# A change to a kernel

A Trainium2 kernel in Tile. Each change is traced through the code before it is run; then its result is given, and at the end why.

## The inputs

From the reference program:

~~~python
D_MODEL = 1024
BATCH = 1
SEQ = 256
DEPTH = 1
A_HEADS = 8
A_HEAD_DIM = 64
A_WIDTH = A_HEADS * A_HEAD_DIM
MOBA_BLOCK = 256
MOBA_TOPK = 3
MOBA_Q_CHUNK = 32
B_HEADS = 8
B_NOPE = 64
B_ROPE = 32
B_V = 64
B_WIDTH = B_HEADS * B_V
Q_LORA = 256
KV_LORA = 128
MLA_Q_BLOCK = 128
PEER_HEADS = 8
PEER_NKEYS = 128
PEER_EXPERTS = PEER_NKEYS * PEER_NKEYS
PEER_HALF = 128
PEER_QDIM = 2 * PEER_HALF
PEER_TOPK = 16
PEER_TOKEN_CHUNK = 128
ROPE_THETA = 10000.0
RMS_EPS = 1e-6
IN_WIDTHS = (A_WIDTH, A_WIDTH, A_WIDTH, Q_LORA, KV_LORA, B_ROPE, D_MODEL, D_MODEL)
IN_TOTAL = 3 * A_WIDTH + Q_LORA + KV_LORA + B_ROPE + 2 * D_MODEL
kernel_name = "hybrid_moba_mla_peer_block"
_drawn_inputs = setup_inputs
def setup_inputs(seed: int = 0) -> dict:
    key = jax.random.key(seed)
    ks = jax.random.split(key, 20)
    f32 = jnp.float32
    L = DEPTH
    def nrm(k, shape, scale):
        return jax.random.normal(k, shape, f32) * scale
    def gain(k, shape):
        return 1.0 + 0.02 * jax.random.normal(k, shape, f32)
    x = jax.random.normal(ks[0], (BATCH, SEQ, D_MODEL), f32)
    positions = jnp.broadcast_to(jnp.arange(SEQ, dtype=jnp.int32), (BATCH, SEQ))
    return {
        "x": x,
        "positions": positions,
        "mix_norm_g": gain(ks[1], (L, D_MODEL)),
        "w_in": nrm(ks[2], (L, D_MODEL, IN_TOTAL), D_MODEL ** -0.5),
        "q_norm_g": gain(ks[3], (L, Q_LORA)),
        "w_q_up": nrm(ks[4], (L, Q_LORA, B_HEADS * (B_NOPE + B_ROPE)), Q_LORA ** -0.5),
        "kv_norm_g": gain(ks[5], (L, KV_LORA)),
        "w_kv_up": nrm(ks[6], (L, KV_LORA, B_HEADS * (B_NOPE + B_V)), KV_LORA ** -0.5),
        "w_branch_a": nrm(ks[7], (L, A_WIDTH, D_MODEL), A_WIDTH ** -0.5),
        "w_branch_b": nrm(ks[8], (L, B_WIDTH, D_MODEL), B_WIDTH ** -0.5),
        "w_out": nrm(ks[9], (L, D_MODEL, D_MODEL), D_MODEL ** -0.5),
        "ffn_norm_g": gain(ks[10], (L, D_MODEL)),
        "w_peer_query": nrm(ks[11], (L, D_MODEL, PEER_HEADS * PEER_QDIM), D_MODEL ** -0.5),
        "peer_sub_keys_1": nrm(ks[12], (L, PEER_HEADS, PEER_NKEYS, PEER_HALF), PEER_HALF ** -0.5),
        "peer_sub_keys_2": nrm(ks[13], (L, PEER_HEADS, PEER_NKEYS, PEER_HALF), PEER_HALF ** -0.5),
        "peer_expert_u": nrm(ks[14], (L, PEER_EXPERTS, D_MODEL), D_MODEL ** -0.5),
        "peer_expert_v": nrm(ks[15], (L, PEER_EXPERTS, D_MODEL), (PEER_HEADS * PEER_TOPK) ** -0.5),
        "final_norm_g": gain(ks[16], (D_MODEL,)),
    }
def setup_inputs(seed=0):
    import zlib
    import numpy as np
    out = dict(_drawn_inputs(seed))
    spreads = {}
    factors = {'mix_norm_g': 8.0,
     'q_norm_g': 8.0,
     'kv_norm_g': 8.0,
     'ffn_norm_g': 45.906,
     'final_norm_g': 8.203}
    for name, (base, spread) in spreads.items():
        noise = np.random.default_rng([zlib.crc32(name.encode()), seed]).standard_normal(out[name].shape)
        drawn = base * np.exp(spread * noise) if base else spread * noise
        out[name] = __import__('jax').numpy.asarray(drawn.astype(out[name].dtype))
    for name, factor in factors.items():
        out[name] = (out[name] * factor).astype(out[name].dtype)
    return out
~~~

## The kernel

This version passes the check below.

~~~python
import math
from contextlib import ExitStack
import ml_dtypes
import numpy as np
import concourse.bass as bass
import concourse.tile as tile
from concourse import mybir
from concourse._compat import with_exitstack
F32 = mybir.dt.float32
F32R = mybir.dt.float32r
BF = mybir.dt.bfloat16
U32 = mybir.dt.uint32
I32 = mybir.dt.int32
AF = mybir.ActivationFunctionType
OP = mybir.AluOpType
AX = mybir.AxisListType
P = 128
T = 256
NT = 2
D = 1024
ND = 8
H = 8
EPS = 1e-6
NEG = -1.0e30
NA = 7
NCAND = 16 + 8 * NA + 8
CHUNKS = (416, 512, 512, 512, 512, 512, 512, 512)
SCALE_A = 1.0 / math.sqrt(64)
SCALE_B = 1.0 / math.sqrt(96)
NZ = 8
NB = 2
NP = 8
C_ID, C_FREQ, C_W = 0, 128, 176
B_ID, B_MASK, B_I16, B_IOTA, B_W = 0, 128, 384, 640, 1664
@with_exitstack
def block_kernel(ctx, tc, consts, constb, pos, x, g_mix, g_ffn, g_fin, w_in, g_q, w_qup, g_kv, w_kvup,
                 w_ba, w_bb, w_out, w_pq, keys, exp_u, exp_v, out):
    nc = tc.nc
    V, S, G, PE = nc.vector, nc.scalar, nc.gpsimd, nc.tensor
    ctx.enter_context(tc.manual_schedule())
    per = ctx.enter_context(tc.tile_pool(name="per", bufs=1))
    wp = ctx.enter_context(tc.tile_pool(name="wp", bufs=4))
    ps = ctx.enter_context(tc.tile_pool(name="ps", bufs=1, space=bass.MemoryType.PSUM))
    dram = ctx.enter_context(tc.tile_pool(name="dram", bufs=1, space=bass.MemoryType.DRAM))
    def acc():
        return ps.tile([P, 512], F32, name="acc", tag="acc", bufs=4)
    def sct():
        return ps.tile([P, 512], F32, name="sc", tag="sc", bufs=2)
    def trt():
        return ps.tile([P, 512], F32, name="tr", tag="tr", bufs=2)
    units = []
    def add(ap, w):
        units.append((ap, w))
        return len(units) - 1
    def flat_units(t, off, n, w):
        return [add(t[:, off + u * w: off + (u + 1) * w], w) for u in range(n)]
    def chunk_units(c):
        return flat_units(w_in, sum(CHUNKS[:c]) * 8, 4, 2 * CHUNKS[c])
    U_C = {c: chunk_units(c) for c in range(3)}
    U_QUP = flat_units(w_qup, 0, 2, 768)
    U_KVUP = flat_units(w_kvup, 0, 1, 1024)
    for c in range(3, 8):
        U_C[c] = chunk_units(c)
    U_BA = [flat_units(w_ba, 2048 * hf, 2, 1024) for hf in range(2)]
    U_BB = [flat_units(w_bb, 2048 * hf, 2, 1024) for hf in range(2)]
    U_OUT = {}
    for dq in range(2):
        for hf in range(2):
            for u in range(2):
                k = 4 * hf + 2 * dq + u
                U_OUT[hf, 2 * dq + u] = add(w_out[:, 1024 * k:1024 * (k + 1)], 1024)
    U_Q, U_U, U_V = {}, {}, {}
    def add_q(h):
        for c in range(2 * h, 2 * h + 2):
            units.append((w_pq[c * P:(c + 1) * P, :], 1024))
            U_Q[c] = len(units) - 1
    def add_u(j):
        units.append((exp_u[j], 1024))
        U_U[j] = len(units) - 1
    for h in range(H):
        add_q(h)
    for j in range(P):
        add_u(j)
    for j in range(P):
        units.append((exp_v[:, j, :], 1024))
        U_V[j] = len(units) - 1
    lo_eng = {i: True for c in range(4, 8) for i in U_C[c]}
    lo_eng.update({i: True for hf in range(2) for i in U_BA[hf]})
    lo_eng.update({U_Q[i]: True for i in range(16)})
    lo_eng.update({U_U[j]: True for j in range(NP)})
    raw, split = {}, {}
    state = {"dma": 0, "split": 0, "end": len(units)}
    def emit_dma():
        i = state["dma"]
        if i >= state["end"]:
            return
        ap, w = units[i]
        raw[i] = wp.tile([P, 1024], F32, name="raw")
        nc.sync.dma_start(raw[i][:, :w], ap)
        state["dma"] += 1
    def emit_split(later=None):
        i = state["split"]
        if i >= state["end"]:
            return
        while state["dma"] <= min(i + 3, state["end"] - 1):
            emit_dma()
        ap, w = units[i]
        r = raw.pop(i)
        hi = wp.tile([P, 1024], F32R, name="hi")
        lo = wp.tile([P, 1024], F32R, name="lo")
        S.activation(hi[:, :w], r[:, :w], AF.Copy)
        e = G if lo_eng.get(i) else V
        def lower():
            e.tensor_tensor(lo[:, :w], r[:, :w], hi[:, :w].bitcast(F32), op=OP.subtract)
        if later is None:
            lower()
        else:
            later.append(lower)
        split[i] = (hi, lo)
        state["split"] += 1
    def wget(i, ahead=2):
        while state["split"] <= min(i + ahead, state["end"] - 1):
            emit_split()
        return split.pop(i)
    def mm3(o, sh, sl, mh, ml, start, stop):
        PE.matmul(o, sh, mh, start=start, stop=False)
        PE.matmul(o, sh, ml, start=False, stop=False)
        PE.matmul(o, sl, mh, start=False, stop=stop)
    ident = per.tile([P, P], F32, name="ident")
    c16 = per.tile([P, B_IOTA - B_I16], BF, name="c16")
    i16b = c16.rearrange("p (a k) -> p a k", a=16)
    iota = per.tile([P, P, NB], BF, name="iota")
    small = per.tile([P, 64], F32, name="small")
    nc.gpsimd.memset(small[:, 63:64], -0.5)
    h2 = per.tile([P, ND, 2, T], F32R, name="h2")
    h2h, h2l = h2[:, :, 0], h2[:, :, 1]
    x2d = dram.tile([T, D], F32, name="x2d")
    gd = dram.tile([P * P * P, 1], F32, name="gd")
    gld = dram.tile([P, P, P], F32, name="gld")
    p1 = ExitStack()
    pb = p1.enter_context(tc.tile_pool(name="pb", bufs=1))
    def n4(name):
        return pb.tile([P, 1024], F32, name=name, tag="n4", bufs=8)
    def t8(name):
        return pb.tile([P, 8, T], F32R, name=name, tag="t8", bufs=4)
    zero = pb.tile([P, 512], F32, name="zero")
    nc.gpsimd.memset(zero, 0.0)
    ones = pb.tile([P, P], F32, name="ones")
    nc.gpsimd.memset(ones, 1.0)
    xt = [n4("x0"), n4("x1")]
    gr, g0 = n4("gr"), n4("g0")
    V.memset(gr, 0.0)
    nc.scalar.dma_start(g0[0:1, :], g_mix)
    nc.scalar.dma_start(ident, consts[:, C_ID:C_ID + P])
    freq = pb.tile([P, 48], F32, name="freq")
    nc.scalar.dma_start(freq, consts[:, C_FREQ:C_FREQ + 48])
    for hf in range(2):
        cs = slice(hf * 512, (hf + 1) * 512)
        for t in range(NT):
            nc.sync.dma_start(xt[t][:, cs], x[t * P:(t + 1) * P, cs])
        for _ in range(2):
            emit_dma()
    zb = zero.bitcast(BF)
    def idle(n):
        o = sct()
        for _ in range(n):
            PE.matmul(o, zb[:, :P], zb[:, :512], start=True, stop=True)
    idle(5)
    gbp = [acc(), acc()]
    def spread(hf):
        cs = slice(hf * 512, (hf + 1) * 512)
        PE.matmul(gbp[hf], ones, gr[:, cs], start=True, stop=True)
    V.tensor_copy(gr[0:1, :512], g0[0:1, :512])
    V.tensor_copy(gr[0:1, 512:], g0[0:1, 512:])
    spread(0)
    idle(2)
    posi = pb.tile([P, 16], I32, name="posi")[:, :NT]
    nc.gpsimd.dma_start(posi, pos)
    gqb = pb.tile([P, 384], F32, name="gqb")
    cb = pb.tile([P, B_I16], BF, name="cb")
    identb = cb[:, B_ID:B_ID + P]
    maskb = cb[:, B_MASK:B_MASK + 2 * P]
    def late_constants():
        nc.gpsimd.dma_start(c16, constb[:, B_I16:B_IOTA])
        nc.gpsimd.dma_start(cb, constb[:, :B_I16])
    tok = small[:, 44:45]
    tokw = pb.tile([P, P], F32, name="tokw")
    zq = [0]
    def clear_gates():
        if zq[0] < NZ:
            w = P * P // NZ
            dst = gd[zq[0] * P * w:(zq[0] + 1) * P * w, :].rearrange("(p a c) o -> p a (c o)", p=P, c=512)
            nc.scalar.dma_start(dst, zero[:, None, :].to_broadcast([P, w // 512, 512]))
            zq[0] += 1
    def rsqrt_mean(ss, n):
        G.tensor_scalar(ss, ss, 1.0 / n, EPS, op0=OP.mult, op1=OP.add)
        G.tensor_tensor(ss, ss, small[:, 63:64], op=OP.pow)
    def quad_T(src, dh, dl, t, b0, nb=4, scale=None, ps_=trt, diag=None):
        tr = ps_()
        for b in range(nb):
            bs = slice(b * P, (b + 1) * P)
            if diag is None:
                PE.transpose(tr[:, bs], src[:, bs], ident)
            else:
                PE.matmul(tr[:, bs], src[:, bs], diag, start=True, stop=True)
        tv = tr[:, :nb * P].rearrange("p (b n) -> p b n", b=nb)
        dst = (slice(None), slice(b0, b0 + nb), slice(t * P, (t + 1) * P))
        if scale is None:
            S.activation(dh[dst], tv, AF.Copy)
            V.tensor_tensor(dl[dst], tv, dh[dst].bitcast(F32), op=OP.subtract)
        else:
            S.activation(dh[dst], tv, AF.Copy, scale=scale)
            V.scalar_tensor_tensor(dl[dst], tv, scale, dh[dst].bitcast(F32), op0=OP.mult, op1=OP.subtract)
    hTh, hTl = t8("hTh"), t8("hTl")
    xg = [n4("xg") for _ in range(NT)]
    def gain_mul(t, hf):
        cs = slice(hf * 512, (hf + 1) * 512)
        V.tensor_tensor(xg[t][:, cs], xt[t][:, cs], gbp[hf], op=OP.mult)
    def x_T(t, hf):
        quad_T(xg[t][:, hf * 512:(hf + 1) * 512], hTh, hTl, t, 4 * hf)
    rs1 = [small[:, t:t + 1] for t in range(NT)]
    def row_scales():
        for t in range(NT):
            junk = n4("junk")
            S.activation(junk, xt[t], AF.Square, accum_out=rs1[t])
            rsqrt_mean(rs1[t], D)
    nstep = [0]
    def step(ids, u, nd, w, th, tl, tiles, before=None, ahead=2):
        nstep[0] += 1
        if nstep[0] > 4 and nstep[0] % 4 == 0:
            clear_gates()
        hi, lo = wget(ids[u], ahead)
        for low in range(2):
            for t in range(NT):
                if before and not low:
                    before(t)
                sl = slice(t * P, (t + 1) * P)
                o = tiles[t][:, :w]
                for k in range(2):
                    db, ws = 2 * u + k, slice(k * w, (k + 1) * w)
                    if low:
                        PE.matmul(o, th[:, db, sl], lo[:, ws], start=False, stop=db == nd - 1)
                    else:
                        PE.matmul(o, th[:, db, sl], hi[:, ws], start=db == 0, stop=False)
                        PE.matmul(o, tl[:, db, sl], hi[:, ws], start=False, stop=False)
    def chunk(c, between=()):
        tiles = [acc(), acc()]
        for u in range(4):
            step(U_C[c], u, ND, CHUNKS[c], hTh, hTl, tiles)
            if u < len(between):
                between[u]()
        return tiles
    def first_chunk():
        tiles = [acc(), acc()]
        gain_mul(0, 0)
        gain_mul(1, 0)
        x_T(0, 0)
        emit_split()
        x_T(1, 0)
        spread(1)
        step(U_C[0], 0, ND, CHUNKS[0], hTh, hTl, tiles, ahead=1)
        gain_mul(0, 1)
        gain_mul(1, 1)
        emit_split()
        step(U_C[0], 1, ND, CHUNKS[0], hTh, hTl, tiles, ahead=0, before=lambda t: t and x_T(0, 1))
        x_T(1, 1)
        step(U_C[0], 2, ND, CHUNKS[0], hTh, hTl, tiles, ahead=1)
        nc.sync.dma_start(gqb[:, :256], g_q.to_broadcast([P, 256]))
        nc.sync.dma_start(gqb[:, 256:], g_kv.to_broadcast([P, 128]))
        step(U_C[0], 3, ND, CHUNKS[0], hTh, hTl, tiles)
        row_scales()
        late_constants()
        emit_split()
        return tiles
    def rope(dst, src, cs, sn, nh, half):
        tc_ = pb.tile([P, 512], F32, name="rc", tag="rc", bufs=2)
        ts_ = pb.tile([P, 512], F32, name="rs", tag="rs", bufs=2)
        w = nh * 2 * half
        sh = [P, nh, 2, half]
        s4 = src.rearrange("p h (z f) -> p h z f", z=2)
        V.tensor_tensor(tc_[:, :w].rearrange("p (h z f) -> p h z f", h=nh, z=2), s4,
                        cs[:, None, None, :].to_broadcast(sh), op=OP.mult)
        V.tensor_tensor(ts_[:, :w].rearrange("p (h z f) -> p h z f", h=nh, z=2), s4,
                        sn[:, None, None, :].to_broadcast(sh), op=OP.mult)
        c3 = tc_[:, :w].rearrange("p (h z) -> p h z", h=nh)
        s3 = ts_[:, :w].rearrange("p (h z) -> p h z", h=nh)
        G.tensor_tensor(dst[:, :, :half], c3[:, :, :half], s3[:, :, half:], op=OP.subtract)
        G.tensor_tensor(dst[:, :, half:], c3[:, :, half:], s3[:, :, :half], op=OP.add)
    posf = pb.tile([P, 32], F32, name="posf")[:, :NT]
    G.tensor_copy(posf, posi)
    ang = pb.tile([P, NT, 48], F32, name="ang")
    kk = pb.tile([P, NT, 48], F32, name="kk")
    kc = pb.tile([P, NT, 48], F32, name="kc")
    arg = pb.tile([P, 2, NT, 48], F32, name="arg")
    trig = pb.tile([P, 2, NT, 48], F32, name="trig")
    trs = pb.tile([P, 2, NT, 32], F32, name="trs")
    def token_numbers():
        V.scalar_tensor_tensor(tokw.rearrange("p (a k) -> p a k", a=8), i16b[:, :8], 16.0,
                               i16b.rearrange("p k a -> p a k")[:, :8], op0=OP.mult, op1=OP.add)
        V.tensor_copy(iota, tokw[:, :, None].to_broadcast([P, P, NB]))
        V.tensor_tensor(tokw, ident, tokw, op=OP.mult)
        V.tensor_reduce(tok, tokw, AX.X, OP.add)
    def angles():
        for t in range(NT):
            G.tensor_scalar(ang[:, t], freq, posf[:, t:t + 1], None, op0=OP.mult)
        MAGIC = 1.5 * 2.0 ** 23
        C1 = 6.28125
        C2 = float(np.float32(np.round((2 * math.pi - C1) * 2 ** 20) / 2 ** 20))
        C3 = 2 * math.pi - C1 - C2
        for w in range(2):
            G.tensor_scalar(kk, ang, 1.0 / (2 * math.pi), 0.25 if w == 0 else 0.0, op0=OP.mult, op1=OP.add)
            G.tensor_scalar(kk, kk, MAGIC, None, op0=OP.add)
            G.tensor_scalar(kk, kk, MAGIC, None, op0=OP.subtract)
            a = arg[:, w]
            for c, prev in ((C1, ang), (C2, a), (C3, a)):
                G.tensor_scalar(kc, kk, -c, None, op0=OP.mult)
                G.tensor_tensor(a, kc, prev, op=OP.add)
            if w == 0:
                G.tensor_scalar(a, a, math.pi / 2, None, op0=OP.add)
            G.tensor_scalar(a, a, 3.1415925, -3.1415925, op0=OP.min, op1=OP.max)
    def sines():
        S.activation(trig, arg, AF.Sin)
        for t in range(NT):
            V.tensor_scalar(trs[:, :, t], trig[:, :, t, :32], rs1[t], None, op0=OP.mult)
    angles()
    lat = first_chunk()
    sines()
    cTh = pb.tile([P, 3, T], F32R, name="cTh")
    cTl = pb.tile([P, 3, T], F32R, name="cTl")
    kpe = pb.tile([P, NT, 32], F32, name="kpe")
    cn = [n4("cn"), n4("cn")]
    def latent_sums(t):
        c = cn[t]
        S.activation(c[:, :416], lat[t][:, :416], AF.Copy, scale=rs1[t])
        for k, (a, b) in enumerate(((0, 256), (256, 384))):
            ss = small[:, 4 + 2 * t + k:5 + 2 * t + k]
            S.activation(c[:, 512 + a:512 + b], c[:, a:b], AF.Square, accum_out=ss)
            rsqrt_mean(ss, b - a)
    def latent_norm(t):
        c = cn[t]
        for k, (a, b) in enumerate(((0, 256), (256, 384))):
            ss = small[:, 4 + 2 * t + k:5 + 2 * t + k]
            V.scalar_tensor_tensor(c[:, 512 + a:512 + b], c[:, a:b], ss, gqb[:, a:b], op0=OP.mult, op1=OP.mult)
        rope(kpe[:, t:t + 1, :], c[:, None, 384:416], trig[:, 0, t, 32:48], trig[:, 1, t, 32:48], 1, 16)
    for t in range(NT):
        latent_sums(t)
    qk_n = [n4("qk"), n4("qk")]
    qaT = pb.tile([P, 4, T], F32, name="qaT", tag="t4", bufs=4)
    kaT = pb.tile([P, 4, T], F32, name="kaT", tag="t4", bufs=4)
    def qa_evac(tiles, which):
        for t in range(NT):
            rope(qk_n[t][:, which * 512:(which + 1) * 512].rearrange("p (h z) -> p h z", h=H),
                 tiles[t].rearrange("p (h z) -> p h z", h=H), trs[:, 0, t], trs[:, 1, t], H, 32)
    def qa_T(which, dst):
        for t in range(NT):
            tr = trt()
            for b in range(4):
                PE.transpose(tr[:, b * P:(b + 1) * P],
                             qk_n[t][:, which * 512 + b * P:which * 512 + (b + 1) * P], ident)
            S.activation(dst[:, :, t * P:(t + 1) * P], tr.rearrange("p (b n) -> p b n", b=4), AF.Copy)
    qps = chunk(1, (lambda: latent_norm(0), lambda: latent_norm(1)))
    qa_evac(qps, 0)
    for t in range(NT):
        quad_T(cn[t][:, 512:], cTh, cTl, t, 0, nb=3)
    kps = chunk(2, (token_numbers,))
    qa_evac(kps, 1)
    qa_T(0, qaT)
    qb_n = [n4("qb"), n4("qb")]
    kb_n = [n4("kb"), n4("kb")]
    vb = [pb.tile([P, 512], F32, name="vb", tag="v", bufs=4) for _ in range(NT)]
    va = [pb.tile([P, 512], F32, name="va", tag="v", bufs=4) for _ in range(NT)]
    for hf in range(2):
        tiles = [acc(), acc()]
        hi, lo = wget(U_QUP[hf])
        for t in range(NT):
            sl = slice(t * P, (t + 1) * P)
            for b in range(2):
                bs = slice(b * 384, (b + 1) * 384)
                mm3(tiles[t][:, :384], cTh[:, b, sl], cTl[:, b, sl], hi[:, bs], lo[:, bs], b == 0, b == 1)
        for t in range(NT):
            src = tiles[t][:, :384].rearrange("p (h z) -> p h z", h=4)
            dst = qb_n[t][:, hf * 384:(hf + 1) * 384].rearrange("p (h z) -> p h z", h=4)
            S.activation(dst[:, :, :64], src[:, :, :64], AF.Copy)
            rope(dst[:, :, 64:], src[:, :, 64:], trig[:, 0, t, 32:48], trig[:, 1, t, 32:48], 4, 16)
    hi, lo = wget(U_KVUP[0])
    for hf in range(2):
        for t in range(NT):
            sl = slice(t * P, (t + 1) * P)
            kd = kb_n[t][:, :768].rearrange("p (h z) -> p h z", h=H)
            ku = acc()
            cs = slice(hf * 512, (hf + 1) * 512)
            mm3(ku, cTh[:, 2, sl], cTl[:, 2, sl], hi[:, cs], lo[:, cs], True, True)
            kv = ku.rearrange("p (h z) -> p h z", h=4)
            S.activation(kd[:, 4 * hf:4 * hf + 4, :64], kv[:, :, :64], AF.Copy)
            V.tensor_copy(vb[t][:, hf * 256:(hf + 1) * 256].rearrange("p (h z) -> p h z", h=4), kv[:, :, 64:])
            if hf == 0:
                G.tensor_copy(kd[:, :, 64:], kpe[:, t:t + 1, :].to_broadcast([P, H, 32]))
    vps = chunk(3)
    qa_T(1, kaT)
    for t in range(NT):
        S.activation(va[t], vps[t], AF.Copy, scale=rs1[t])
    qbT = t8("qbT")
    kbT = t8("kbT")
    def mla_T(src, dst, t, hf):
        tr = acc()
        for b in range(4):
            h = 4 * hf + b
            PE.transpose(tr[:96, b * P:(b + 1) * P], src[t][:, h * 96:(h + 1) * 96], ident)
        V.tensor_copy(dst.bitcast(F32)[:96, 4 * hf:4 * hf + 4, t * P:(t + 1) * P],
                      tr[:96].rearrange("p (b n) -> p b n", b=4))
    mla_steps = [(s, d, t, hf) for s, d in ((qb_n, qbT), (kb_n, kbT)) for t in range(NT) for hf in range(2)]
    ya = pb.tile([P, NT, 512], F32, name="ya", tag="y", bufs=2)
    yb = pb.tile([P, NT, 512], F32, name="yb", tag="y", bufs=2)
    heads = []
    for h in range(H):
        r = slice((h % 2) * 64, (h % 2) * 64 + 64)
        heads.append((qaT[r, h // 2, :], kaT[r, h // 2, :], va, h, SCALE_A, ya))
    for h in range(H):
        heads.append((qbT.bitcast(F32)[:96, h, :], kbT.bitcast(F32)[:96, h, :], vb, h, SCALE_B, yb))
    live = {}
    def att_a(i):
        q, k, v, h, sc, y = heads[i]
        s = sct()
        PE.matmul(s[:, :256], q[:, 128:], k, start=True, stop=False, skip_group_check=True)
        PE.matmul(s[:, 256:384], q[:, :128], k[:, :128], start=False, stop=False, skip_group_check=True)
        PE.matmul(s[:, 128:384], identb, maskb, start=False, stop=True, skip_group_check=True)
        st = pb.tile([P, 16], F32, name="st", tag="st", bufs=4)
        V.tensor_reduce(st[:, 0:1], s[:, 256:384], AX.X, OP.max)
        V.tensor_reduce(st[:, 1:2], s[:, :256], AX.X, OP.max)
        V.tensor_scalar(st[:, 2:4], st[:, 0:2], -sc, None, op0=OP.mult)
        p = pb.tile([P, 384], F32, name="p", tag="p", bufs=2)
        S.activation(p[:, :128], s[:, 256:384], AF.Exp, bias=st[:, 2:3], scale=sc, accum_out=st[:, 4:5])
        S.activation(p[:, 128:], s[:, :256], AF.Exp, bias=st[:, 3:4], scale=sc, accum_out=st[:, 5:6])
        live[i] = (p, st)
    def att_b(i):
        p, st = live[i]
        tr = trt()
        for b in range(3):
            PE.transpose(tr[:, b * P:(b + 1) * P], p[:, b * P:(b + 1) * P], ident)
        pt = pb.tile([P, 384], F32, name="pt", tag="pt", bufs=2)
        V.tensor_copy(pt, tr[:, :384])
        live[i] = (pt, st, tr)
    def att_c(i):
        q, k, v, h, sc, y = heads[i]
        pt, st, tr = live.pop(i)
        hs = slice(h * 64, (h + 1) * 64)
        PE.matmul(tr[:, 384:448], pt[:, :128], v[0][:, hs], start=True, stop=True)
        PE.matmul(tr[:, 448:512], pt[:, 128:256], v[0][:, hs], start=True, stop=False)
        PE.matmul(tr[:, 448:512], pt[:, 256:384], v[1][:, hs], start=False, stop=True)
        V.reciprocal(st[:, 6:8], st[:, 4:6])
        V.tensor_tensor(y[:, :, hs], tr[:, 384:512].rearrange("p (t z) -> p t z", t=2),
                        st[:, 6:8, None].to_broadcast([P, 2, 64]), op=OP.mult)
    tg = [[pb.tile([P, 1024], F32, name=f"tg{g}{t}") for t in range(NT)] for g in range(2)]
    rsh = small[:, 12:14]
    V.tensor_scalar(rsh, small[:, 0:2], 0.5, None, op0=OP.mult)
    yT = {}
    def y_T(y, g, t):
        if t == 0:
            yT[g] = [pb.tile([P, 4, T], F32R, name=f"yT{g}{k}", tag="t4", bufs=4) for k in range(2)]
        quad_T(y[:, t], yT[g][0], yT[g][1], t, 0, ps_=acc)
    def gate_gen(c):
        tiles = [acc(), acc()]
        for u in range(4):
            step(U_C[4 + c], u, ND, 512, hTh, hTl, tiles)
            if u == 3:
                for t in range(NT):
                    S.activation(tg[c // 2][t][:, (c % 2) * 512:(c % 2 + 1) * 512], tiles[t], AF.Tanh,
                                 scale=rsh[:, t:t + 1])
            yield
    def branch_gen(g, hf):
        tiles = [acc(), acc()]
        cs = slice(hf * 512, (hf + 1) * 512)
        for u in range(2):
            step((U_BA, U_BB)[g][hf], u, 4, 512, yT[g][0], yT[g][1], tiles)
            if u == 1:
                for t in range(NT):
                    V.scalar_tensor_tensor(tg[g][t][:, cs], tg[g][t][:, cs], 1.0, tiles[t], op0=OP.add, op1=OP.mult)
                    if g == 1:
                        V.tensor_tensor(tg[1][t][:, cs], tg[1][t][:, cs], tg[0][t][:, cs], op=OP.add)
            yield
    def fillers():
        for c in range(4):
            yield from gate_gen(c)
        for hf in range(2):
            yield from branch_gen(0, hf)
    fill = fillers()
    def filler():
        next(fill, None)
    NHD = 2 * H
    for i in range(NHD + 2):
        if i < NHD:
            att_a(i)
        if i < 8:
            mla_T(*mla_steps[i])
        filler()
        if 0 < i <= NHD:
            att_b(i - 1)
        if i > 1:
            att_c(i - 2)
        if i in (11, 12):
            y_T(ya, 0, i - 11)
    filler()
    for t in range(NT):
        y_T(yb, 1, t)
    filler()
    filler()
    mTh, mTl = t8("mTh"), t8("mTl")
    def merge_T(hf):
        for t in range(NT):
            quad_T(tg[1][t][:, hf * 512:(hf + 1) * 512], mTh, mTl, t, 4 * hf, scale=0.5)
    for _ in branch_gen(1, 0):
        pass
    bb1 = branch_gen(1, 1)
    next(bb1)
    merge_T(0)
    for _ in bb1:
        pass
    gb = n4("gb")
    nc.gpsimd.dma_start(gb, g_ffn.to_broadcast([P, D]))
    wo = [[acc(), acc()], [acc(), acc()]]
    for hf in range(2):
        for u in range(2):
            step({k: U_OUT[hf, k] for k in range(4)}, u, ND, 512, mTh, mTl, wo[hf])
            if (hf, u) == (0, 0):
                merge_T(1)
    x2 = [n4("x2") for _ in range(NT)]
    hg = [n4("hg") for _ in range(NT)]
    ss2 = small[:, 32:38]
    dg = [gqb[:, t * P:(t + 1) * P] for t in range(NT)]
    def residual(t, a, b, k, last_part=None):
        cs = slice(a, b)
        if last_part is None:
            V.tensor_tensor(x2[t][:, cs], wo[a // 512][t][:, a % 512:a % 512 + b - a], xt[t][:, cs], op=OP.add)
        else:
            V.tensor_tensor(x2[t][:, cs], x2[t][:, cs], last_part[:, :b - a], op=OP.add)
        S.activation(tg[0][t][:, cs], x2[t][:, cs], AF.Square, accum_out=ss2[:, 2 * k + t:2 * k + t + 1])
    def h2_gain(t, a, b):
        V.tensor_tensor(hg[t][:, a:b], x2[t][:, a:b], gb[:, a:b], op=OP.mult)
    def h2_T(t, hf, ps_=trt):
        quad_T(hg[t][:, hf * 512:(hf + 1) * 512], h2h, h2l, t, 4 * hf, ps_=ps_, diag=dg[t])
    wl = {(hf, u): wget(U_OUT[hf, 2 + u], 0) for hf in range(2) for u in range(2)}
    def out_mm(t, a, b, own=None):
        sl = slice(t * P, (t + 1) * P)
        hf, c0 = divmod(a, 512)
        for k in range(4):
            hi, lo = wl[hf, k // 2]
            cs = slice((k % 2) * 512 + c0, (k % 2) * 512 + c0 + b - a)
            o = wo[hf][t][:, c0:c0 + b - a] if own is None else own[:, :b - a]
            mm3(o, mTh[:, 4 + k, sl], mTl[:, 4 + k, sl], hi[:, cs], lo[:, cs], own is not None and k == 0, k == 3)
    def sq_sum(t, k, last=False):
        ss = ss2[:, t:t + 1]
        if k == 0:
            V.tensor_scalar(ss, ss, 1.0 / D, EPS, op0=OP.mult, op1=OP.add)
        else:
            V.scalar_tensor_tensor(ss, ss2[:, 2 * k + t:2 * k + t + 1], 1.0 / D, ss, op0=OP.mult, op1=OP.add)
        if last:
            G.tensor_tensor(ss, ss, small[:, 63:64], op=OP.pow)
            S.activation(dg[t], ident, AF.Copy, scale=ss)
    for hf in range(2):
        out_mm(0, 512 * hf, 512 * hf + 512)
        residual(0, 512 * hf, 512 * hf + 512, hf)
        h2_gain(0, 512 * hf, 512 * hf + 512)
        sq_sum(0, hf, hf == 1)
    lower = []
    emit_split(lower)
    out_mm(1, 0, 512)
    residual(1, 0, 512, 0)
    h2_gain(1, 0, 512)
    out_mm(1, 512, 768)
    residual(1, 512, 768, 1)
    V.tensor_tensor(x2[1][:, 768:], wo[1][1][:, 256:], xt[1][:, 768:], op=OP.add)
    sq_sum(1, 0)
    h2_gain(1, 512, 768)
    sq_sum(1, 1)
    own = sct()
    out_mm(1, 768, 1024, own)
    residual(1, 768, 1024, 2, own)
    h2_gain(1, 768, 1024)
    sq_sum(1, 2, True)
    lower.pop()()
    h2_T(0, 0, acc)
    h2_T(0, 1)
    idle(5)
    h2_T(1, 0)
    h2_T(1, 1, acc)
    for t in range(NT):
        nc.sync.dma_start(x2d[t * P:(t + 1) * P, :], x2[t])
    p1.close()
    mp = ctx.enter_context(tc.tile_pool(name="mp", bufs=1))
    gm = mp.tile([P, P, T], F32, name="gm")
    at = [0]
    def temp(cols):
        a = at[0]
        n = -(-cols // T)
        at[0] = a + n
        return gm[:, P - a - n:P - a, :].rearrange("p a b -> p (a b)")[:, :cols]
    HG = H // 2
    BT = [(t, g) for t in range(NT) for g in range(2)]
    def chk(ap):
        return ap.rearrange("p (c h k) -> p c h k", c=2, h=HG)
    kt = temp(2 * H * P).rearrange("p (c n) -> p c n", n=P)
    nc.sync.dma_start(kt, keys)
    mval = {b: chk(temp(P)) for b in BT}
    midx = {b: chk(temp(P).bitcast(U32)) for b in BT}
    cand = {b: temp(HG * NCAND).rearrange("p (h c) -> p h c", h=HG) for b in BT}
    bpos = {b: temp(HG * 16).bitcast(U32).rearrange("p (h k) -> p h k", h=HG) for b in BT}
    best = {b: temp(64).rearrange("p (h k) -> p h k", h=HG) for b in BT}
    dec = temp(6 * 64).rearrange("p (c k) -> p c k", c=6)
    oh = temp(1024).bitcast(BF).rearrange("p (h a k) -> p h a k", h=H, a=16)
    ix = temp(P).bitcast(BF).rearrange("p (h z) -> p h z", z=2)
    ab = temp(64).bitcast(BF).rearrange("p (c h k) -> p c h k", c=2, h=HG)
    rep = [temp(P) for _ in range(2)]
    ij = temp(P).rearrange("p (c k) -> p c k", c=2)
    sel = temp(3 * P).rearrange("p (c k) -> p c k", c=3)
    gate = [mp.tile([P, 64], F32, name=f"gate{g}") for g in range(2)]
    addr = [mp.tile([P, 64], U32, name=f"addr{g}") for g in range(2)]
    ijT = mp.tile([P, 2, P], BF, name="ijT")
    gTh = mp.tile([P, P], F32R, name="gTh")
    gTl = mp.tile([P, P], F32, name="gTl")
    gsum = small[:, 48:52]
    T0, T1 = slice(0, P), slice(P, T)
    held = []
    gp = ctx.enter_context(tc.tile_pool(name="gp", bufs=4))
    def spill():
        while held:
            k, g = held.pop()
            nc.sync.dma_start(gld[k], g)
    def gelu_in(j, so, keep=False):
        S.activation(gm[:, j, T0], so[:, T0], AF.Gelu)
        gl = gp.tile([P, P], F32, name="gs", bufs=3)
        S.activation(gl, so[:, T1], AF.Gelu)
        if keep:
            V.tensor_tensor(gm[:, j, T1], gm[:, j, T1], gl, op=OP.mult)
        else:
            spill()
            held.append((j, gl))
    def u_mm(j):
        hi, lo = wget(U_U[j])
        s = sct()
        so = s[:, :T]
        for b in range(ND):
            bs = slice(b * P, (b + 1) * P)
            PE.matmul(so, hi[:, bs], h2h[:, b, :], start=b == 0, stop=False)
            PE.matmul(so, hi[:, bs], h2l[:, b, :], start=False, stop=False)
            PE.matmul(so, lo[:, bs], h2h[:, b, :], start=False, stop=b == ND - 1)
        return so
    def u_block(j, keep=False):
        gelu_in(j, u_mm(j), keep)
    def u_wide(j):
        hi, lo = wget(U_U[j])
        s = sct()
        for b in range(ND):
            PE.matmul(s, hi[:, b * P:(b + 1) * P], h2[:, b].rearrange("p z n -> p (z n)"), start=b == 0, stop=False)
        for b in range(ND):
            PE.matmul(s[:, :T], lo[:, b * P:(b + 1) * P], h2h[:, b, :], start=False, stop=b == ND - 1)
        return s
    def u_sum(s):
        u = gp.tile([P, T], F32, name="us", tag="us", bufs=3)
        S.activation(u, s[:, T:], AF.Copy)
        V.tensor_tensor(u, u, s[:, :T], op=OP.add)
        return u
    qs = {}
    p2 = ExitStack()
    qp = p2.enter_context(tc.tile_pool(name="qp", bufs=1))
    def query(n):
        hi, lo = wget(U_Q[n])
        q = sct()
        for k, (w, m) in enumerate(((hi, h2h), (hi, h2l), (lo, h2h))):
            for b in range(ND):
                PE.matmul(q[:, :T], w[:, b * P:(b + 1) * P], m[:, b, :], start=k == 0 and b == 0, stop=k == 2 and b == ND - 1)
        qs[n] = qp.tile([P, T], F32, name="qt", bufs=4)
        S.activation(qs[n], q[:, :T], AF.Copy)
    def scores(n):
        s = acc()[:, :T].rearrange("p (t n) -> p t n", t=NT)
        qt = qs.pop(n)
        for t in range(NT):
            PE.matmul(s[:, t, :], qt[:, t * P:(t + 1) * P], kt[:, n, :], start=True, stop=True)
        g, r = divmod(n // 2, HG)
        top16([(mval[t, g][:, n % 2, r, :], midx[t, g][:, n % 2, r, :], s[:, t, :], rep[t]) for t in range(NT)])
    def top16(jobs):
        n = range(len(jobs))
        for val, idx, src, r in jobs:
            V.max(val[:, 0:8], src)
        for val, idx, src, r in jobs:
            V.match_replace(r, val[:, 0:8], src, -3.0e38)
        for val, idx, src, r in jobs:
            V.max_index(idx[:, 0:8], val[:, 0:8], src)
        for val, idx, src, r in jobs:
            V.max(val[:, 8:16], r)
        for val, idx, src, r in jobs:
            V.max_index(idx[:, 8:16], val[:, 8:16], r)
    def candidates(b):
        m, c = mval[b], cand[b]
        V.tensor_tensor(c[:, :, 0:16], m[:, 0, :, 0:1].to_broadcast([P, HG, 16]), m[:, 1], op=OP.add)
        V.tensor_tensor(c[:, :, 16:16 + 8 * NA].rearrange("p h (a b) -> p h a b", a=NA),
                        m[:, 0, :, 1:1 + NA, None].to_broadcast([P, HG, NA, 8]),
                        m[:, 1, :, None, 0:8].to_broadcast([P, HG, NA, 8]), op=OP.add)
        V.tensor_tensor(c[:, :, 16 + 8 * NA:], m[:, 0, :, 1 + NA:16],
                        m[:, 1, :, 0:1].to_broadcast([P, HG, 8]), op=OP.add)
    def retrieve_top(b, h):
        c, pos = cand[b], bpos[b]
        top16([(best[b][:, h + k, :], pos[:, h + k, :], c[:, h + k, :], rep[k][:, :NCAND]) for k in range(2)])
    def gates(b):
        t, g = b
        return sel[:, 2, g * 64:(g + 1) * 64] if t else gate[g]
    def gate_in(b):
        V.tensor_tensor(gates(b).rearrange("p (h k) -> p h k", h=HG), best[b],
                        best[b][:, :, 0:1].to_broadcast([P, HG, 16]), op=OP.subtract)
    def gate_exp(b):
        S.activation(gates(b), gates(b), AF.Exp)
    def gate_norm(b):
        e = gates(b).rearrange("p (h k) -> p h k", h=HG)
        V.tensor_reduce(gsum, e, AX.X, OP.add)
        V.reciprocal(gsum, gsum)
        V.tensor_tensor(e, e, gsum[:, :, None].to_broadcast([P, HG, 16]), op=OP.mult)
    def decode(b):
        d = dec
        pf = bpos[b].rearrange("p h k -> p (h k)")
        V.tensor_copy(ix, midx[b].rearrange("p c h k -> p (c h k)")[:, :, None].to_broadcast([P, P, 2]))
        V.tensor_scalar(d[:, 0].bitcast(U32), pf, 3, None, op0=OP.logical_shift_right)
        V.tensor_scalar(d[:, 1].bitcast(U32), pf, 7, None, op0=OP.bitwise_and)
        V.tensor_copy(d[:, 4], pf)
        V.tensor_copy(d[:, 3], d[:, 0].bitcast(U32))
        V.tensor_copy(d[:, 5], d[:, 1].bitcast(U32))
        V.tensor_scalar(d[:, 0], d[:, 3], 1.0, 8.0, op0=OP.is_equal, op1=OP.mult)
        V.scalar_tensor_tensor(d[:, 5], d[:, 4], 15.5 + 8 * NA, d[:, 5], op0=OP.is_lt, op1=OP.mult)
        V.tensor_scalar(d[:, 3], d[:, 3], -1.0, 0.0, op0=OP.add, op1=OP.max)
        V.tensor_tensor(ab[:, 1].rearrange("p h k -> p (h k)"), d[:, 5], d[:, 0], op=OP.add)
        V.scalar_tensor_tensor(ab[:, 0].rearrange("p h k -> p (h k)"), d[:, 4], -float(8 + 8 * NA), d[:, 3],
                               op0=OP.add, op1=OP.max)
    def pick_keys(b, k):
        abv = ab.rearrange("p c h k -> p (c h) k")
        if k == 0:
            V.tensor_tensor(oh, abv[:, :, None, :].to_broadcast([P, H, 16, 16]),
                            i16b[:, None, :, :].to_broadcast([P, H, 16, 16]), op=OP.is_equal)
            return
        o2 = oh.rearrange("p h a (k z) -> p (h a) k z", z=2)
        V.tensor_tensor(o2, o2, ix[:, :, None, :].to_broadcast([P, P, 8, 2]), op=OP.mult)
    def fold_keys(b):
        n = 8
        while n > 1:
            V.tensor_tensor(oh[:, :, :n], oh[:, :, :n], oh[:, :, n:2 * n], op=OP.add)
            n //= 2
        o4 = oh.rearrange("p (c h) a k -> p c h a k", c=2)
        t, g = b
        dst = sel[:, 0:2, g * 64:(g + 1) * 64] if t else ij
        V.tensor_tensor(dst.rearrange("p c (h k) -> p c h k", h=HG), o4[:, :, :, 0], o4[:, :, :, 1], op=OP.add)
        if t == 0:
            V.scalar_tensor_tensor(ij[:, 0], ij[:, 1], float(P), ij[:, 0], op0=OP.mult, op1=OP.add)
            V.tensor_scalar(addr[g], ij[:, 0], float(P), tok, op0=OP.mult, op1=OP.add)
    SYNC = mybir.DependencyInfo(mybir.DependencyClass.Sync, mybir.DependencyReason.DATA)
    ends = []
    def post(g):
        for h in range(HG):
            own = []
            for k in range(16):
                c = slice(16 * h + k, 16 * h + k + 1)
                i = nc.gpsimd.indirect_dma_start(
                    out=gd[:, :], out_offset=bass.IndirectOffsetOnAxis(ap=addr[g][:, c], axis=0),
                    in_=gate[g][:, c], in_offset=None, compute_op=OP.add if g or h else OP.bypass).ins
                nc.gpsimd.nop()
                for m in own:
                    tc.declare_no_dep(i, m, reason="other experts")
                if k == 0:
                    for m in ends:
                        tc.add_manual_dep(i, m.name, SYNC, reason="same tokens, next head")
                own.append(i)
            ends[:] = own
    BO = ((0, 0), (1, 0), (0, 1), (1, 1))
    def find():
        for b in BO:
            candidates(b)
            retrieve_top(b, 0)
            yield
            retrieve_top(b, 2)
            gate_in(b)
            yield
    def read():
        for b in BO:
            decode(b)
            yield
            pick_keys(b, 0)
            yield
            if b == BO[0]:
                for e in BO:
                    gate_exp(e)
            pick_keys(b, 1)
            yield
            gate_norm(b)
            fold_keys(b)
            if b[0] == 0:
                post(b[1])
            yield
            yield
    work = find()
    for n in range(2 * H):
        query(n)
        if n:
            scores(n - 1)
        if n > H and n % 2:
            next(work)
    done = [0]
    def more_u(n):
        for _ in range(n):
            u_block(done[0])
            done[0] += 1
    more_u(1)
    scores(2 * H - 1)
    p2.close()
    for _ in range(4):
        more_u(1)
        next(work)
    while done[0] < NP - 2:
        more_u(1)
    for _ in read():
        more_u(1)
    def index_T():
        tr = trt()
        for k in range(2):
            PE.transpose(tr[:, k * P:(k + 1) * P], sel[:, k], ident)
        S.activation(ijT, tr[:, :2 * P].rearrange("p (k n) -> p k n", k=2), AF.Copy)
    def gate_T():
        tr = trt()
        PE.transpose(tr[:, :P], sel[:, 2], ident)
        S.activation(gTh, tr[:, :P], AF.Copy)
        V.tensor_tensor(gTl, tr[:, :P], gTh.bitcast(F32), op=OP.subtract)
    more_u(1)
    index_T()
    gate_T()
    more_u(1)
    p3 = ExitStack()
    op = p3.enter_context(tc.tile_pool(name="op", bufs=2))
    NQ = P // NB
    ohi, ohj, ohw, gps = {}, {}, {}, {}
    def onehots(q):
        if q < NQ:
            qs_ = slice(q * NB, (q + 1) * NB)
            ohj[q] = op.tile([P, P, NB], BF, name="oj")
            V.tensor_tensor(ohj[q], ijT[:, 1, None, qs_].to_broadcast([P, P, NB]), iota, op=OP.is_equal)
            ohi[q] = op.tile([P, NB, P], F32R, name="oi")
            V.tensor_tensor(ohi[q], ijT[:, 0, qs_, None].to_broadcast([P, NB, P]),
                            iota[:, None, :, 0].to_broadcast([P, NB, P]), op=OP.is_equal)
    def weigh(q):
        if q < NQ:
            o = ohj.pop(q)
            ohw[q] = op.tile([P, NB, 2, P], F32R, name="ow")
            for k in range(NB):
                t = slice(q * NB + k, q * NB + k + 1)
                S.activation(ohw[q][:, k, 0], o[:, :, k], AF.Copy, scale=gTh.bitcast(F32)[:, t])
                V.tensor_scalar(ohw[q][:, k, 1], o[:, :, k], gTl[:, t], None, op0=OP.mult)
    def scatter(q):
        oi, ow = ohi.pop(q), ohw.pop(q)
        gps[q] = acc().rearrange("p (t z n) -> p t z n", t=NB, z=2)
        for k in range(NB):
            PE.matmul(gps[q][:, k], oi[:, k], ow[:, k], start=True, stop=True)
    def place(q):
        gv = gps.pop(q).rearrange("p t z n -> p z n t")
        dst = gm[:, :, P + q * NB:P + (q + 1) * NB]
        S.activation(dst, gv[:, 0], AF.Copy)
        V.tensor_tensor(dst, dst, gv[:, 1], op=OP.add)
    onehots(0)
    weigh(0)
    onehots(1)
    more_u(1)
    pend = None
    for q in range(NQ):
        scatter(q)
        u = u_sum(pend[1]) if pend else None
        weigh(q + 1)
        onehots(q + 2)
        new = done[0], u_wide(done[0])
        done[0] += 1
        if pend:
            gelu_in(pend[0], u)
        pend = new
        place(q)
        if q % 3 == 2:
            u = u_sum(pend[1])
            new = done[0], u_wide(done[0])
            done[0] += 1
            gelu_in(pend[0], u)
            pend = new
    gelu_in(pend[0], u_sum(pend[1]))
    spill()
    p3.close()
    NS = done[0]
    pend = None
    while done[0] < P - 8:
        u = u_sum(pend[1]) if pend else None
        new = done[0], u_wide(done[0])
        done[0] += 1
        if pend:
            gelu_in(pend[0], u, True)
        pend = new
    if pend:
        gelu_in(pend[0], u_sum(pend[1]), True)
    vp = ctx.enter_context(tc.tile_pool(name="vp", bufs=6))
    av, rl = {}, {}
    gview = gd.rearrange("(j i t) o -> j i (t o)", j=P, i=P)
    def reload(j):
        if j < P:
            rl[j] = gp.tile([P, T], F32, name="rl", tag="us", bufs=3)
            i = nc.sync.dma_start(rl[j][:, T0], gview[j]).ins
            for m in ends:
                tc.add_manual_dep(i, m.name, SYNC, reason="gates of all heads")
            if j < NS:
                nc.sync.dma_start(rl[j][:, T1], gld[j])
    def a_mult(j):
        if j < P:
            w = T if j < NS else P
            V.tensor_tensor(gm[:, j, :w], gm[:, j, :w], rl.pop(j)[:, :w], op=OP.mult)
    def a_split(j):
        ah = vp.tile([P, T], F32R, name="ah", tag="s1")
        al = vp.tile([P, T], F32R, name="al", tag="s1")
        S.activation(ah, gm[:, j, :], AF.Copy)
        V.tensor_tensor(al, gm[:, j, :], ah.bitcast(F32), op=OP.subtract)
        av[j] = (ah, al)
    yo = [[acc(), acc()], [acc(), acc()]]
    LAST = 3
    def v_mm(j, t, a=0, b=1024, own=None):
        hi, lo, ah, al = vv[j]
        sl = slice(t * P, (t + 1) * P)
        cuts = [(c, min(c + 512, b)) for c in range(a, b, 512)]
        for st, mv in ((ah, hi), (ah, lo), (al, hi)):
            for c, d in cuts:
                o = yo[t][c // 512][:, c % 512:c % 512 + d - c] if own is None else own[:, :d - c]
                PE.matmul(o, st[:, sl], mv[:, c:d], start=j == (0 if own is None else P - LAST) and mv is hi and st is ah,
                          stop=j == P - 1 and st is al)
    vv = {}
    for j in range(3):
        reload(j)
    for j in range(done[0], P):
        if j == P - 3:
            a_mult(0)
            a_mult(1)
            a_split(0)
        u_block(j, True)
    for j in range(P):
        if j + 1 < P:
            a_split(j + 1)
        a_mult(j + 2)
        reload(j + 3)
        vv[j] = (*wget(U_V[j]), *av.pop(j))
        if j < P - LAST:
            for t in range(NT):
                v_mm(j, t)
            del vv[j]
    def spent(k):
        return gm[:, 4 * k:4 * k + 4, :].rearrange("p a b -> p (a b)")
    xr = [spent(t) for t in range(NT)]
    gf, xo = spent(2), spent(3)
    xg = [spent(4 + t) for t in range(NT)]
    for t in range(NT):
        nc.sync.dma_start(xr[t], x2d[t * P:(t + 1) * P, :])
    nc.sync.dma_start(gf, g_fin.to_broadcast([P, D]))
    ssf = small[:, 40:44]
    ssl = small[:, 52:53]
    def last_add(t, a, b, ss, own=None):
        cs = slice(a, b)
        p = yo[t][a // 512][:, a % 512:a % 512 + b - a] if own is None else own[:, :b - a]
        V.tensor_tensor(xr[t][:, cs], xr[t][:, cs], p, op=OP.add)
        S.activation(xo[:, cs], xr[t][:, cs], AF.Square, accum_out=ss)
    def last_gain(e, t, a, b):
        e.tensor_tensor(xg[t][:, a:b], xr[t][:, a:b], gf[:, a:b], op=OP.mult)
    def last_sum(t, part=None, last=False):
        ss = ssf[:, t:t + 1]
        if part is None:
            V.tensor_scalar(ss, ss, 1.0 / D, EPS, op0=OP.mult, op1=OP.add)
        else:
            V.scalar_tensor_tensor(ss, part, 1.0 / D, ss, op0=OP.mult, op1=OP.add)
        if last:
            G.tensor_tensor(ss, ss, small[:, 63:64], op=OP.pow)
    def finish(t, a, b, e, q):
        ss = ssf[:, t:t + 1]
        if e is S:
            S.activation(xg[t][:, a:b], xg[t][:, a:b], AF.Copy, scale=ss)
        else:
            e.tensor_scalar(xg[t][:, a:b], xg[t][:, a:b], ss, None, op0=OP.mult)
        q.dma_start(out[t * P:(t + 1) * P, a:b], xg[t][:, a:b])
    for j in range(P - LAST, P):
        v_mm(j, 0)
    for j in range(P - LAST, P):
        v_mm(j, 1, 0, 512)
    for j in range(P - LAST, P):
        v_mm(j, 1, 512, 768)
    own = trt()
    for j in range(P - LAST, P):
        v_mm(j, 1, 768, 1024, own)
    s0, s1 = ssf[:, 2:3], ssf[:, 3:4]
    last_add(0, 0, 512, ssf[:, 0:1])
    last_gain(G, 0, 0, 512)
    last_add(0, 512, 1024, s0)
    last_gain(V, 0, 512, 1024)
    last_sum(0)
    last_sum(0, s0, True)
    last_add(1, 0, 512, ssf[:, 1:2])
    finish(0, 0, 512, V, nc.sync)
    finish(0, 512, 1024, G, nc.sync)
    last_add(1, 512, 768, s1)
    V.tensor_tensor(xr[1][:, 768:], xr[1][:, 768:], yo[1][1][:, 256:], op=OP.add)
    last_add(1, 768, 1024, ssl, own)
    last_sum(1)
    last_sum(1, s1)
    last_gain(V, 1, 512, 1024)
    last_sum(1, ssl, True)
    V.scalar_tensor_tensor(xg[1][:, :512], xr[1][:, :512], ssf[:, 1:2], gf[:, :512], op0=OP.mult, op1=OP.mult)
    nc.sync.dma_start(out[P:2 * P, :512], xg[1][:, :512])
    finish(1, 512, 1024, S, nc.scalar)
_OUTS = [((T, D), 'float32')]
def _constants():
    c = np.zeros((P, C_W), np.float32)
    c[:, C_ID:C_ID + P] = np.eye(P)
    for o, dim in ((0, 64), (32, 32)):
        f = np.float32(10000.0) ** (-np.arange(0, dim, 2, dtype=np.float32) / np.float32(dim))
        c[:, C_FREQ + o:C_FREQ + o + dim // 2] = f.astype(np.float32)
    b = np.zeros((P, B_W), np.float32)
    b[:, B_ID:B_ID + P] = np.eye(P)
    b[:, B_MASK:B_MASK + 2 * P] = np.where(np.arange(2 * P)[None, :] % P <= np.arange(P)[:, None], 0.0, NEG)
    b[:, B_I16:B_I16 + 256] = np.repeat(np.arange(16), 16)
    b[:, B_IOTA:B_IOTA + 1024] = np.repeat(np.arange(P), 8)
    return c, b.astype(ml_dtypes.bfloat16)
def _layout(x, positions, mix_norm_g, w_in, q_norm_g, w_q_up, kv_norm_g, w_kv_up, w_branch_a, w_branch_b,
            w_out, ffn_norm_g, w_peer_query, peer_sub_keys_1, peer_sub_keys_2, peer_expert_u,
            peer_expert_v, final_norm_g):
    def halves(a, nd, n):
        a = np.asarray(a)[0].reshape(nd, P, 2, n)
        return a.transpose(1, 2, 0, 3).reshape(P, 2 * nd * n)
    c32, c16 = _constants()
    w = np.asarray(w_in)[0]
    edges = {0: 1536, 1: 0, 2: 512, 3: 1024, 4: 1952, 5: 2464, 6: 2976, 7: 3488}
    wi = np.concatenate([w[:, edges[c]:edges[c] + n].reshape(8, P, n).transpose(1, 0, 2).reshape(P, 8 * n)
                         for c, n in enumerate(CHUNKS)], axis=1)
    wq = np.asarray(w_peer_query)[0].reshape(8, P, 16, P).transpose(2, 1, 0, 3).reshape(16 * P, 1024)
    k1, k2 = np.asarray(peer_sub_keys_1)[0], np.asarray(peer_sub_keys_2)[0]
    kt = np.stack([k1, k2], axis=1).transpose(3, 0, 1, 2).reshape(P, 16, P)
    u = np.asarray(peer_expert_u)[0].reshape(P, P, 8, P).transpose(1, 3, 2, 0).reshape(P, P, 1024)
    v = np.asarray(peer_expert_v)[0].reshape(P, P, 1024)
    return {
        "consts": c32,
        "constb": c16,
        "pos": np.asarray(positions).reshape(NT, P).T,
        "x": np.asarray(x)[0],
        "g_mix": np.asarray(mix_norm_g),
        "g_ffn": np.asarray(ffn_norm_g),
        "g_fin": np.asarray(final_norm_g)[None],
        "w_in": wi,
        "g_q": np.asarray(q_norm_g),
        "w_qup": halves(w_q_up, 2, 384),
        "g_kv": np.asarray(kv_norm_g),
        "w_kvup": np.asarray(w_kv_up)[0],
        "w_ba": halves(w_branch_a, 4, 512),
        "w_bb": halves(w_branch_b, 4, 512),
        "w_out": halves(w_out, 8, 512),
        "w_pq": wq,
        "keys": kt,
        "exp_u": u,
        "exp_v": v,
    }
def kernel(**inputs):
    import concourse.bacc as _bacc
    import concourse.tile as _tile
    from concourse import mybir as _mybir
    from concourse.bass_utils import run_bass_kernel_spmd as _run
    nc = _bacc.Bacc("TRN2", target_bir_lowering=False, num_devices=1)
    arrays, args = {}, []
    for name, a in _layout(**inputs).items():
        a = np.ascontiguousarray(a)
        arrays[f"in_{name}_dram"] = a
        args.append(nc.dram_tensor(f"in_{name}_dram", a.shape, _mybir.dt.from_np(a.dtype), kind="ExternalInput").ap())
    for i, (shape, dtype) in enumerate(_OUTS):
        dt = _mybir.dt.from_np(np.dtype(dtype))
        args.append(nc.dram_tensor(f"out_{i}_dram", shape, dt, kind="ExternalOutput").ap())
    with _tile.TileContext(nc) as tc:
        block_kernel(tc, *args)
    r = _run(nc, [arrays], core_ids=[0])
    return r.results[0]["out_0_dram"].reshape(1, T, D)
~~~

## The check

Each version is built for the chip and then run in the instruction-level simulator with its race detector on. The run must end, and the outputs must be finite and agree with the reference within bounds. A version can fail by a data race, a semaphore race, a deadlock, NaN or inf, wrong values, a read of memory that it has not written, or a refusal by the build. The simulator fills memory that was never written with NaN and refuses most reads of bytes that still belong to an earlier tile. Tile gives a tile its slot at its first write; tiles of one tag take their slots in the order in which the code first writes them, while other ready work may be reordered; a deadlock over slots is found when the kernel is built. The race detector takes semaphore waits and drains, with what follows from them, as order. Queue order serves between TensorE's matmuls and transposes, except in the row-tile case below; on another engine it does not order a compute instruction's write after an earlier compute instruction's read, whatever the distance. It also counts as data races, when nothing orders them, two engines on one PSUM bank and 32-partition quadrant, reads included; two matmuls from different row tiles of one tiling mode into one bank and quadrant; and two Pool instructions in which different Q7 cores both read or both write the same 16 partitions, the cores being counted from each operand's start partition. A wait on an engine's compute instruction covers its earlier compute instructions. Most reads of SBUF or PSUM bytes last written under another tensor's name are refused, padding included.

## Change 1, to the kernel above

~~~diff
--- before.py
+++ after.py
@@ -634,18 +634,6 @@
         else:
             spill()
             held.append((j, gl))
-    def u_mm(j):
-        hi, lo = wget(U_U[j])
-        s = sct()
-        so = s[:, :T]
-        for b in range(ND):
-            bs = slice(b * P, (b + 1) * P)
-            PE.matmul(so, hi[:, bs], h2h[:, b, :], start=b == 0, stop=False)
-            PE.matmul(so, hi[:, bs], h2l[:, b, :], start=False, stop=False)
-            PE.matmul(so, lo[:, bs], h2h[:, b, :], start=False, stop=b == ND - 1)
-        return so
-    def u_block(j, keep=False):
-        gelu_in(j, u_mm(j), keep)
     def u_wide(j):
         hi, lo = wget(U_U[j])
         s = sct()
@@ -659,6 +647,18 @@
         S.activation(u, s[:, T:], AF.Copy)
         V.tensor_tensor(u, u, s[:, :T], op=OP.add)
         return u
+    pend = []
+    def u_block(j, keep=False, between=None):
+        u = u_sum(pend[0][1]) if pend else None
+        new = j, u_wide(j)
+        if between:
+            between()
+        if pend:
+            gelu_in(pend.pop()[0], u, keep)
+        pend.append(new)
+    def u_end(keep=False):
+        j, s = pend.pop()
+        gelu_in(j, u_sum(s), keep)
     qs = {}
     p2 = ExitStack()
     qp = p2.enter_context(tc.tile_pool(name="qp", bufs=1))
@@ -792,6 +792,7 @@
                 post(b[1])
             yield
             yield
+            yield
     work = find()
     for n in range(2 * H):
         query(n)
@@ -862,38 +863,20 @@
     weigh(0)
     onehots(1)
     more_u(1)
-    pend = None
+    def pair(q):
+        weigh(q + 1)
+        onehots(q + 2)
     for q in range(NQ):
         scatter(q)
-        u = u_sum(pend[1]) if pend else None
-        weigh(q + 1)
-        onehots(q + 2)
-        new = done[0], u_wide(done[0])
+        u_block(done[0], between=lambda: pair(q))
         done[0] += 1
-        if pend:
-            gelu_in(pend[0], u)
-        pend = new
         place(q)
         if q % 3 == 2:
-            u = u_sum(pend[1])
-            new = done[0], u_wide(done[0])
-            done[0] += 1
-            gelu_in(pend[0], u)
-            pend = new
-    gelu_in(pend[0], u_sum(pend[1]))
+            more_u(1)
+    u_end()
     spill()
     p3.close()
     NS = done[0]
-    pend = None
-    while done[0] < P - 8:
-        u = u_sum(pend[1]) if pend else None
-        new = done[0], u_wide(done[0])
-        done[0] += 1
-        if pend:
-            gelu_in(pend[0], u, True)
-        pend = new
-    if pend:
-        gelu_in(pend[0], u_sum(pend[1]), True)
     vp = ctx.enter_context(tc.tile_pool(name="vp", bufs=6))
     av, rl = {}, {}
     gview = gd.rearrange("(j i t) o -> j i (t o)", j=P, i=P)
@@ -935,6 +918,7 @@
             a_mult(1)
             a_split(0)
         u_block(j, True)
+    u_end(True)
     for j in range(P):
         if j + 1 < P:
             a_split(j + 1)
~~~

### Trace

1. The hunks, in order.
 - `u_mm` and the narrow `u_block` go. They used one `sc` PSUM tile (T columns) and one `gs` tile, and no `us` tile.
 - A list `pend`, a delayed `u_block(j, keep, between)` and `u_end` arrive. They use `u_wide` (the whole `sc` bank) and `u_sum` (tag `us`, bufs=3, in `gp`).
 - `read()` has one more `yield` per entry of `BO`, which moves `done[0]`.
 - The scatter loop goes through `u_block(..., between=lambda: pair(q))` and `more_u(1)`, then `u_end()` and `spill()`. `NS` moves.
 - The keep loop up to `P - 8` is removed, so the final loop `range(done[0], P)` is longer.
 - `u_end(True)` follows the final loop.

2. Counts. `more_u(1)` gives 1, four more give 5, and `while done[0] < NP - 2` gives 6. `read()` used to yield 5*4 = 20 times and now yields 24 times, giving 30. The two `more_u(1)` around `index_T` and `gate_T` give 32, and the one after `onehots(1)` gives 33. The loop adds 64 blocks plus 21 (q = 2, 5, ..., 62), giving 118. So NS = 118 (was 114), and the final loop runs j = 118..127, ten blocks. No index passes 127, and each unit of `U_U` is taken once, in order.

3. Do the new early blocks overwrite the temporaries inside `gm`? Rows used by `temp`: kt 8, mval 4, midx 4, cand 4*2 = 8, bpos 4, best 4, dec 2, oh 4, ix 1, ab 1, rep 2, ij 1, sel 2, together 45, so rows 83..127. Blocks traced before `gate_T` have j <= 30, and with the delay only j <= 29 is written by then. Row 83 is reached in the scatter loop, after the last reads of `sel`. This closes.

4. Which half of each block goes where? With keep False, `gelu_in` writes `gm[:, j, T0]` and spills T1 to `gld[j]`. `u_block` applies the flag to the earlier block. The last delayed block at the end of scatter is 117, flushed by `u_end()` with keep False, then `spill()`. 117 < NS, so `reload` fetches `gld[117]`. At j = 118 `pend` is empty, so no block receives the wrong flag. Blocks 118..127 are all kept, and their T1 gates were placed already. The values line up.

5. PSUM in `u_block`. `u_sum` has `S.activation(u, s[:, T:], AF.Copy)` and then `V.tensor_tensor(u, u, s[:, :T], op=OP.add)`. Both read the same bank, which would be a collision if unordered, but V reads `u`, which S writes, so a wait separates them. V has one PSUM tensor input, as the Trainium skill's PSUM page demands. In `u_wide`, the first matmul starts over all 512 columns and the `lo` matmuls accumulate on [0, 256) with start=False, whose bits are set. The sums are right.

6. Slots of `sc` (bufs=2). Within a block the older tile's reads are emitted before the tile after the new one is requested. At the first wide blocks `query` has finished with `sct()`. `scores(15)` uses `acc` and `index_T` uses `trt`. No third `sc` tile is needed while two are held.

7. Names and closures. `lambda: pair(q)` is called inside the same trip, so `q` is current. `pair` runs `weigh(q + 1)` and `onehots(q + 2)` in the earlier order. `pend` is a list and is only mutated, so it needs no rebinding. `p2.close()` comes while block 0 is pending, but its tile is in `ps`, not `qp`. These close. The pool sizes do not change: `us` is already three 1 KiB slots in `gp`.

8. Slots of `us` (bufs=3) before `p3.close()`. In each `u_block`, `u` is written, then read twice by `gelu_in` (T0 and T1) in the same trip. At most one is live in trace order, so this phase is free of a cycle.

9. Slots of `us` in the final phase. The other user of the tag is `reload`: `rl[j] = gp.tile([P, T], F32, name="rl", tag="us", bufs=3)`. The code runs `for j in range(3): reload(j)` ahead of the final block loop, so rl[0], rl[1] and rl[2] are first written there by DMA and take all three slots. Their releases come only from `a_mult`, through `rl.pop(j)`.

10. The final loop by hand.
 - j = 118: `pend` empty, `u_wide(118)`, no `us` tile.
 - j = 119: `u = u_sum(pend[0][1])` asks for a fourth `us` tile. Its first write, the ScalarE copy, needs the end of rl[0], whose reader is `a_mult(0)`.
 - `a_mult(0)` stands under `if j == P - 3`, that is j = 125, six trips later. rl[1] is freed there too, and rl[2] by `a_mult(2)` in the last loop.
 Does the removed code have this order? There the `us` tiles ended with the loop to `P - 8`, before the reloads, and the last eight blocks used `u_mm`, with no `us` tile. So the hazard is new.

11. Could `a_mult(0)` run ahead of the blocked copy? It is a VectorE instruction. Ahead of it in VectorE's program are the `V.tensor_tensor(u, u, s[:, :T], ...)` of block 118 and the keep multiply of `gelu_in`, both hanging on the ScalarE copy. The kernel enters `tc.manual_schedule()`, whose name points to each engine keeping the written order. The queue of VectorE is strict FIFO by the Trainium skill's TensorE page. The cycle is then: copy of u(118) waits for the release of rl[0]; that waits for `a_mult(0)`; that stands behind the add into u(118); that waits for the copy.

12. Is a slot wait on a later reader always fatal? No: `emit_split(lower)` writes a fifth `hi` while `wl` holds four, and is freed by the later `out_mm(1, 0, 512)`. But that reader is on TensorE, with nothing of the blocked ScalarE work ahead of it, and the VectorE part is put off through `lower`. In the final phase the releasing reader sits behind a dependent on its own engine, so that escape is absent. Only if the scheduler hoisted `a_mult(0)` over earlier VectorE work would the cycle open. In that case one freed slot would serve all later `u_sum` tiles, since each ends in its trip.

13. The remaining place is `u_end(True)` after the loop, which flushes block 127 before `a_split(127)` and `a_mult(127)`. Its order is right, and `a_mult(0)` and `a_mult(1)` precede it. It adds nothing to the failure.

14. Weighing. The arithmetic, the bank order, the `gm` overlay and the spill split hold. The one fault is the `us` tag: three reloaded tiles fill it before block 119 needs a slot, and the release comes from VectorE work written after the dependents. With written order kept under `manual_schedule`, the expected result is a deadlock over slots found at build. The residual doubt is whether the scheduler may move `a_mult(0)` forward.

Verdict before the run: it deadlocks (chance of passing: 6 in 100).

### Result

The version deadlocked.

~~~text
DeadlockException: Deadlock detected!
Tile us_7840 (needed by I-7841, InstActivation from kernel.py::647) is waiting for a slot of tag 'us' (without tag= or offset=, a tile's tag is its name) of pool 'gp' (bufs=3); all of that tag's slots are held by rl_7808, rl_7811, rl_7814.
Tile sc_7879 (needed by I-7880, InstMatmult from kernel.py::641) is waiting for a slot of tag 'sc' (without tag= or offset=, a tile's tag is its name) of pool 'ps' (bufs=2); all of that tag's slots are held by sc_7823, sc_7849.
Tile raw_7873 (needed by I-7874, InstDMACopy from kernel.py::99) is waiting for a slot of tag 'raw' (without tag= or offset=, a tile's tag is its name) of pool 'wp' (bufs=4); all of that tag's slots are held by raw_7730, raw_7763, raw_7817, raw_7843.
If the tiles on a line above must be live at the same time, raise bufs= for their tag or give some of them another tag.
  line 1057, in kernel: with _tile.TileContext(nc) as tc:
~~~

## Trying a fix

Steps 9 to 11 found it: us_7840 is block 118's sum, and rl_7808, rl_7811, rl_7814 are `rl[0]` to `rl[2]`. One slot must stay free until `a_mult(0)`. Delaying `reload(2)` supplies it without the SBUF that a separate three-slot tag would add.

~~~diff
--- before.py
+++ after.py
@@ -911,5 +911,5 @@
                           stop=j == P - 1 and st is al)
     vv = {}
-    for j in range(3):
+    for j in range(2):
         reload(j)
     for j in range(done[0], P):
@@ -917,4 +917,5 @@
             a_mult(0)
             a_mult(1)
+            reload(2)
             a_split(0)
         u_block(j, True)
~~~

Two reloads leave one `us` slot; each sum's two Gelu reads precede the next sum's copy on ScalarE, so it recycles. At j = 125 two slots are freed before `reload(2)` takes one, and `a_mult(2)` still follows it. Each slot wait then points to earlier code, and the pool keeps its size. The remaining risk is a later fault which the deadlock hid; the wide blocks, spill split and `gm` rows trace clean, so passing is likely. Chance of passing: 90 in 100.

The patched version passed the check.

The pass confirms that two early reloads leave `us` room for the sums of blocks 118 to 123, and the slots freed at j = 125 for that of block 124, and that no second fault was hidden behind the deadlock; the patched version was not run on a chip. The patch cures the fault for the check and keeps every delayed block. In exchange, `reload(2)` is no longer issued ahead of the final blocks but at j = 125.

## Why change 1 failed

The message gives the first half of the deciding rule: a tile waits until a slot of its tag is free. The other half follows from it: the releasing reader must not stand behind work that needs that tile. Before the change, the order of the code protected these lines: every `us` sum was finished before the first reload, and the narrow blocks written between `reload(2)` and `reload(3)` took none.

On a chip. The build stops while the instructions are being ordered, so no program exists and nothing reaches a chip.

The trace in hindsight. The forecast before the run was right, and steps 9 to 11 decided it. The counts hold on a recount: 24 yields, 33 blocks before the scatter loop, 85 in it, NS = 118, and 45 rows of temporaries from row 83. Step 12 names a wrong engine: the unit that `emit_split(lower)` splits is `U_Q[0]`, which `lo_eng` lists, so the subtraction put off through `lower` runs on GpSimd and not on VectorE. The verdict does not turn on it.

Step 11 rested partly on the name `manual_schedule`. The deadlock settles the doubt in steps 12 and 14: `a_mult(0)` was not moved forward to free a slot. The message names the holders of `us`, not the VectorE instruction on which the release waits; the pass of the patched version, which changes only where `rl[2]` is reloaded, bears out that the three reloads were the fault.

To carry over. When a change lengthens the use of a helper that takes tiles of a shared tag, list the tag's other users over the new range. Check that at least one held slot is freed without waiting, in the order of the freeing instruction's own engine or through another engine, for work that needs the new tile.
